# Rebalancing weight preparation between the Scalar and Vector engines around the gated linear recurrence, with a new chunk layout for its output projection

A Trainium2 kernel in raw Bass, reviewed for correctness before it was run.

## The reference

~~~python
import math
import jax, jax.numpy as jnp
from jax import lax
import numpy as np
D_MODEL = 1024
BATCH = 1
SEQ = 256
DEPTH = 2
N_MIXERS = 2
N_META = 16
RMS_EPS = 1e-6
RET_HEADS = 4
RET_QK_DIM = D_MODEL // RET_HEADS
RET_V_DIM = 2 * D_MODEL // RET_HEADS
RET_CHUNK = 128
ROPE_BASE = 10000.0
LRU_WIDTH = D_MODEL
LRU_BLOCKS = 4
LRU_BLOCK_W = LRU_WIDTH // LRU_BLOCKS
LRU_C = 8.0
LRU_CONV_W = 4
LRU_CONV_LEFT = 2
FFN_HIDDEN = 3 * D_MODEL
FFN_CONV_W = 3
FFN_CONV_LEFT = 1
N_RET = (DEPTH + 1) // 2
N_LRU = DEPTH // 2
kernel_name = "hybrid_retention_rglru_convffn_encoder"
def rmsnorm(x, g):
    xf = x.astype(jnp.float32)
    y = xf * lax.rsqrt(jnp.mean(xf * xf, axis=-1, keepdims=True) + RMS_EPS)
    return (y * g.astype(jnp.float32)).astype(x.dtype)
def dwconv(x, w, b, left):
    K, C = w.shape
    y = lax.conv_general_dilated(
        x, w.astype(x.dtype)[:, None, :], window_strides=(1,),
        padding=[(left, K - 1 - left)], dimension_numbers=("NWC", "WIO", "NWC"),
        feature_group_count=C)
    return y + b.astype(x.dtype)
def rotary(x, pos):
    d = x.shape[-1]
    inv = ROPE_BASE ** (-jnp.arange(0, d, 2, dtype=jnp.float32) / d)
    ang = pos[:, None] * inv[None, :]
    cos = jnp.cos(ang)[None, :, None, :]
    sin = jnp.sin(ang)[None, :, None, :]
    x1, x2 = x[..., : d // 2], x[..., d // 2:]
    return jnp.concatenate([x1 * cos - x2 * sin, x2 * cos + x1 * sin], axis=-1)
def retention_one_direction(q, k, v, log_gamma, include_diag):
    B, H, Tp, dk = q.shape
    dv = v.shape[-1]
    C = RET_CHUNK
    N = Tp // C
    idx = jnp.arange(C, dtype=jnp.float32)
    diff = idx[:, None] - idx[None, :]
    mask = diff >= 0 if include_diag else diff > 0
    lg = log_gamma[:, None, None]
    intra_decay = jnp.where(mask[None], jnp.exp(lg * jnp.maximum(diff, 0.0)[None]), 0.0)
    q_decay = jnp.exp(log_gamma[:, None] * (idx + 1.0)[None])[..., None]
    k_decay = jnp.exp(log_gamma[:, None] * (C - 1.0 - idx)[None])[..., None]
    chunk_decay = jnp.exp(log_gamma * C)[:, None, None]
    def to_chunks(t):
        return t.reshape(B, H, N, C, t.shape[-1]).transpose(2, 0, 1, 3, 4)
    def body(R, inp):
        qc, kc, vc = inp
        s = jnp.einsum("bhid,bhjd->bhij", qc, kc) * intra_decay
        o = jnp.einsum("bhij,bhje->bhie", s, vc) + jnp.einsum("bhid,bhde->bhie", qc, R) * q_decay
        R = chunk_decay * R + jnp.einsum("bhjd,bhje->bhde", kc * k_decay, vc)
        return R, o
    R0 = jnp.zeros((B, H, dk, dv), jnp.float32)
    _, o = lax.scan(body, R0, (to_chunks(q), to_chunks(k), to_chunks(v)))
    return o.transpose(1, 2, 0, 3, 4).reshape(B, H, Tp, dv)
def retention_mixer(h, w_in, w_out, pos):
    B, T, _ = h.shape
    proj = h @ w_in
    q, k, v, g = jnp.split(proj, [D_MODEL, 2 * D_MODEL, 4 * D_MODEL], axis=-1)
    q = rotary(q.astype(jnp.float32).reshape(B, T, RET_HEADS, RET_QK_DIM), pos)
    k = rotary(k.astype(jnp.float32).reshape(B, T, RET_HEADS, RET_QK_DIM), pos) * (RET_QK_DIM ** -0.5)
    v = v.astype(jnp.float32).reshape(B, T, RET_HEADS, RET_V_DIM)
    pad = (-T) % RET_CHUNK
    def prep(t):
        return jnp.pad(t.transpose(0, 2, 1, 3), ((0, 0), (0, 0), (pad, 0), (0, 0)))
    q, k, v = prep(q), prep(k), prep(v)
    log_gamma = jnp.log1p(-jnp.exp2(-5.0 - jnp.arange(RET_HEADS, dtype=jnp.float32)))
    fwd = retention_one_direction(q, k, v, log_gamma, True)
    flip = lambda t: jnp.flip(t, axis=2)
    bwd = flip(retention_one_direction(flip(q), flip(k), flip(v), log_gamma, False))
    o = (fwd + bwd)[:, :, pad:].transpose(0, 2, 1, 3)
    mu = jnp.mean(o, axis=-1, keepdims=True)
    var = jnp.var(o, axis=-1, keepdims=True)
    o = ((o - mu) * lax.rsqrt(var + RMS_EPS)).reshape(B, T, RET_HEADS * RET_V_DIM)
    y = jax.nn.silu(g.astype(jnp.float32)) * o
    return y.astype(h.dtype) @ w_out
def rglru_one_direction(x, w_a, b_a, w_i, b_i, lam, reverse):
    B, T, R = x.shape
    xb = x.reshape(B, T, LRU_BLOCKS, LRU_BLOCK_W)
    ga = jnp.einsum("btnd,nde->btne", xb, w_a.astype(jnp.float32)).reshape(B, T, R) + b_a.astype(jnp.float32)
    gi = jnp.einsum("btnd,nde->btne", xb, w_i.astype(jnp.float32)).reshape(B, T, R) + b_i.astype(jnp.float32)
    r = jax.nn.sigmoid(ga)
    i = jax.nn.sigmoid(gi)
    log_a = -LRU_C * r * jax.nn.softplus(-lam.astype(jnp.float32))
    a = jnp.exp(log_a)
    u = jnp.sqrt(-jnp.expm1(2.0 * log_a)) * (i * x)
    def combine(e1, e2):
        a1, b1 = e1
        a2, b2 = e2
        return a1 * a2, a2 * b1 + b2
    _, hs = lax.associative_scan(combine, (a, u), reverse=reverse, axis=1)
    return hs
def rglru_mixer(h, w_in, conv_w, conv_b, w_a, b_a, w_i, b_i, lam, w_out):
    proj = h @ w_in
    gate, xr = jnp.split(proj, 2, axis=-1)
    xr = dwconv(xr, conv_w, conv_b, LRU_CONV_LEFT).astype(jnp.float32)
    y = (rglru_one_direction(xr, w_a[0], b_a[0], w_i[0], b_i[0], lam[0], False)
         + rglru_one_direction(xr, w_a[1], b_a[1], w_i[1], b_i[1], lam[1], True))
    y = y * jax.nn.gelu(gate.astype(jnp.float32), approximate=True)
    return y.astype(h.dtype) @ w_out
def conv_ffn(h, w_in, conv_w, conv_b, w_out):
    u = dwconv(h @ w_in, conv_w, conv_b, FFN_CONV_LEFT)
    val, gate = jnp.split(u, 2, axis=-1)
    return (jax.nn.gelu(gate, approximate=True) * val) @ w_out
def setup_inputs(seed: int = 0) -> dict:
    key = jax.random.key(seed)
    ks = jax.random.split(key, 20)
    D, R, F, NB, bw = D_MODEL, LRU_WIDTH, FFN_HIDDEN, LRU_BLOCKS, LRU_BLOCK_W
    nrm = jax.random.normal
    a0 = jax.random.uniform(ks[12], (N_LRU, 2, R), jnp.float32, 0.9, 0.999)
    p = a0 ** (1.0 / LRU_C)
    lam = jnp.log(p) - jnp.log1p(-p)
    return {
        "x": nrm(ks[0], (BATCH, SEQ, D), jnp.float32),
        "meta_tokens": nrm(ks[1], (N_META, D), jnp.float32),
        "norm_gains": 1.0 + 0.05 * nrm(ks[2], (DEPTH, 4, D), jnp.float32),
        "ret_w_in": nrm(ks[3], (N_RET, D, 6 * D), jnp.float32) * D ** -0.5,
        "ret_w_out": nrm(ks[4], (N_RET, 2 * D, D), jnp.float32) * (2 * D) ** -0.5,
        "lru_w_in": nrm(ks[5], (N_LRU, D, 2 * R), jnp.float32) * D ** -0.5,
        "lru_conv_w": nrm(ks[6], (N_LRU, LRU_CONV_W, R), jnp.float32) * LRU_CONV_W ** -0.5,
        "lru_conv_b": 0.01 * nrm(ks[7], (N_LRU, R), jnp.float32),
        "lru_w_a": nrm(ks[8], (N_LRU, 2, NB, bw, bw), jnp.float32) * bw ** -0.5,
        "lru_b_a": 0.01 * nrm(ks[9], (N_LRU, 2, R), jnp.float32),
        "lru_w_i": nrm(ks[10], (N_LRU, 2, NB, bw, bw), jnp.float32) * bw ** -0.5,
        "lru_b_i": 0.01 * nrm(ks[11], (N_LRU, 2, R), jnp.float32),
        "lru_lambda": lam,
        "lru_w_out": nrm(ks[13], (N_LRU, R, D), jnp.float32) * R ** -0.5,
        "ffn_w_in": nrm(ks[14], (DEPTH, D, 2 * F), jnp.float32) * D ** -0.5,
        "ffn_conv_w": nrm(ks[15], (DEPTH, FFN_CONV_W, 2 * F), jnp.float32) * FFN_CONV_W ** -0.5,
        "ffn_conv_b": 0.01 * nrm(ks[16], (DEPTH, 2 * F), jnp.float32),
        "ffn_w_out": nrm(ks[17], (DEPTH, F, D), jnp.float32) * F ** -0.5,
    }
def reference(x, meta_tokens, norm_gains, ret_w_in, ret_w_out, lru_w_in, lru_conv_w,
              lru_conv_b, lru_w_a, lru_b_a, lru_w_i, lru_b_i, lru_lambda, lru_w_out,
              ffn_w_in, ffn_conv_w, ffn_conv_b, ffn_w_out):
    B = x.shape[0]
    meta = jnp.broadcast_to(meta_tokens.astype(x.dtype)[None], (B, N_META, D_MODEL))
    h = jnp.concatenate([meta, x], axis=1)
    pos = jnp.arange(h.shape[1], dtype=jnp.float32)
    for i in range(DEPTH):
        g = norm_gains[i]
        j = i // N_MIXERS
        a = rmsnorm(h, g[0])
        if i % N_MIXERS == 0:
            m = retention_mixer(a, ret_w_in[j], ret_w_out[j], pos)
        else:
            m = rglru_mixer(a, lru_w_in[j], lru_conv_w[j], lru_conv_b[j], lru_w_a[j],
                            lru_b_a[j], lru_w_i[j], lru_b_i[j], lru_lambda[j], lru_w_out[j])
        h = h + rmsnorm(m, g[1])
        f = conv_ffn(rmsnorm(h, g[2]), ffn_w_in[i], ffn_conv_w[i], ffn_conv_b[i], ffn_w_out[i])
        h = h + rmsnorm(f, g[3])
    return h[:, N_META:]
_drawn_inputs = setup_inputs
def setup_inputs(seed=0):
    import zlib
    import numpy as np
    out = dict(_drawn_inputs(seed))
    spreads = {}
    factors = {'lru_b_a': 45.412, 'lru_b_i': 27.139, 'ffn_conv_b': 3.056}
    for name, (base, spread) in spreads.items():
        noise = np.random.default_rng([zlib.crc32(name.encode()), seed]).standard_normal(out[name].shape)
        drawn = base * np.exp(spread * noise) if base else spread * noise
        out[name] = __import__('jax').numpy.asarray(drawn.astype(out[name].dtype))
    for name, factor in factors.items():
        out[name] = (out[name] * factor).astype(out[name].dtype)
    return out
~~~

## The kernel before

This version passed the check below.

Parts that the change does not touch are left out, as marked.

~~~python
from contextlib import ExitStack
import concourse.bass as bass
from concourse import mybir
import numpy as np
F32 = mybir.dt.float32
F16 = mybir.dt.float16
ALU = mybir.AluOpType
ACTF = mybir.ActivationFunctionType
AX_X = mybir.AxisListType.X
P = 128
BANK = 512
EPS = 1e-6
W_SCALE = 2.0 ** 6
A_SCALE = 2.0 ** 4
UNSCALE = 1.0 / (W_SCALE * A_SCALE)
D = 1024
SEQ = 256
META = 16
T = SEQ + META
DT = D // P
HEADS = 4
FFN = 3 * D
FT = FFN // P
LRU_TAPS, LRU_LEFT = 4, 2
LRU_BLOCKS = 4
TOK_TILES = [(0, P), (P, P), (2 * P, T - 2 * P)]
NTT = len(TOK_TILES)
HEAD_V = 2 * D // HEADS
DECAY_W = 2 * P + T
KC = 8
CW = 512
SUB = 4
RET_IN = [3 * h for h in range(HEADS)]
RET_OUT = 3 * HEADS
FFN_CHUNKS = 2 * FFN // CW
FFN_OUT_K = FFN // (KC * P)
# ... lines 37 to 42 left out
CHUNKS = FFN1_OUT + 2 * FFN_OUT_K
def ffn_out(layer, n):
    return FFN1_OUT + n if layer else FFN0_OUT + n + (2 if n >= FFN_OUT_K else 0)
def used(c, q=SUB - 1):
    return SUB * (c - (2 if c > GW1 else 0)) + q + 1
def before(c):
    return c - (4 if c in (GW1 + 1, GW1 + 2) else 2)
RET_OUT_ORDER = [(0, 0), (0, 1), (1, 0), (1, 1)]
_order = ([("pre", 0)] + [("head", h) for h in range(HEADS)] + [("post", 0)]
          + [(w, i) for i in (1, 2) for w in ("pre", "post")] + [("pre", 3)])
ESTIMATE = {which: n + 1 for n, which in enumerate(_order)}
MEAN = {which: n + 1 for n, which in enumerate(w for w in _order if w[0] != "head")}
Y_FFN = [HEADS, HEADS + FFN_CHUNKS + 4]
Y_LRU = HEADS + FFN_CHUNKS
PAR_ROWS = [8 * DT, 88, 4 * FT, 4 * FT, 4 * FT, 4 * FT]
PAR_COL = [0, 0, 88, 88 + 4 * FT, 88 + 8 * FT, 88 + 12 * FT]
# ... lines 59 to 62 left out
def build(nc, x, meta, gains, ret_w_in, ret_w_out, lru_w_in, lru_conv_w, lru_conv_b, lru_w_a, lru_b_a,
# ... lines 64 to 66 left out
    with ctx:
        def sb(name, shape, dt=F32):
            return ctx.enter_context(nc.sbuf_tensor(name, shape, dt))
        def sem(name):
            return ctx.enter_context(nc.semaphore(name))
# ... lines 72 to 158 left out
        ps = ctx.enter_context(nc.psum_tensor("ps", [P, 8, BANK], F32))
        X, Y = 0, 4
        GATE_SET = [X, Y, X, Y, Y, X, Y, X]
        STAT = X
        STAT_IN = Y + 3
        GAINS = Y + 3
        PARAMS = Y + 3
        H_ROW = [X + 2, X + 3, Y + 2, Y + 3]
        GN = X + 3
        def gain(norm, dt):
            return gains_sb[:, norm * DT + dt:norm * DT + dt + 1]
        LC, LB, LBA, LBI, LL = 0, 32, 40, 56, 72
# ... lines 171 to 270 left out
        pool_step = sem("pool_step")
        def landed(c):
            gates = sum(g <= c and g % 2 == c % 2 for g in (GW0, GW1))
            return 32 * (c // 2 + 1) + 32 * gates
        def flat(w, c, q):
            return w[c % 2][:, 2 * q:2 * q + 2, :].rearrange("p a b -> p (a b)")
        def part(w, gw, c, q):
# ... lines 278 to 280 left out
        def _(sp):
# ... lines 282 to 286 left out
            sp.dma_start(*gain_load).then_inc(gain_landed, 16)
            def load(c, pieces, i=0):
                s = c % 2
                for half in range(2):
                    if c >= 2:
                        sp.wait_ge(wlo_made, SUB * (c - 2) + 2 * half + 2 + 2 * SUB * i)
                    views = pieces(half)
                    for dst, src in views:
                        sp.dma_start(dst, src).then_inc(w_landed[s][half], max(16, 32 // len(views)))
            def rows(w, k0, half):
                k = k0 + half * KC // 2
                return w.rearrange("(k p) n -> p k n", p=P)[:, k:k + KC // 2, :]
            def half_slot(c, half):
                return stage[c % 2][:, half * KC // 2:(half + 1) * KC // 2, :]
            def load_plain(c, w, k0, n0):
                load(c, lambda half: [(half_slot(c, half), rows(w, k0, half)[:, :, n0:n0 + CW])])
            def load_pair(c, w, n0, n1, i=0):
                def columns(half, n):
                    return rows(w, 0, half)[:, :, n:n + CW // 2] if isinstance(i, int) and i == 0 else \
                        rows(w, 0, half)[:, :, bass.ds(i * CW + n, CW // 2)]
                load(c, lambda half: [(half_slot(c, half)[:, :, 0:CW // 2], columns(half, n0)),
                                      (half_slot(c, half)[:, :, CW // 2:CW], columns(half, n1))], i)
            def load_gates(c, block0):
                def pieces(half):
                    n = block0 + half
                    to = half_slot(c, half).rearrange("p a b -> p (a b)").rearrange(
                        "p (d g k e) -> p d g k e", d=2, g=2, k=2)
                    return [(to[:, d, g, :, :], w[0, d, n].rearrange("(k p) e -> p k e", p=P))
                            for g, w in enumerate((lru_w_a, lru_w_i)) for d in range(2)]
                load(c, pieces)
            wi, wo = ret_w_in[0], ret_w_out[0]
            for h in range(HEADS):
                load_pair(RET_IN[h], wi, h * 2 * P, D + h * 2 * P)
                if h == 0:
# ... lines 321 to 328 left out
            for n, (half, kg) in enumerate(RET_OUT_ORDER):
                load_plain(RET_OUT + n, wo, kg * KC, half * CW)
            def load_ffn(layer, first_in):
                with sp.Fori(0, FFN_CHUNKS // 2) as i:
                    for b in range(2):
                        load_pair(first_in + b, ffn_w_in[layer], b * 2 * P, FFN + b * 2 * P, i)
                for n in range(2 * FFN_OUT_K):
                    if (layer, n) == (0, FFN_OUT_K):
                        load_gates(GW0, 0)
                        load_gates(GW1, 2)
                    load_plain(ffn_out(layer, n), ffn_w_out[layer], (n % FFN_OUT_K) * KC,
                               n // FFN_OUT_K * CW)
            load_ffn(0, FFN0_IN)
            for c, n0 in ((XR0, D), (XR1, D + CW), (GT0, 0), (GT1, CW)):
                load_plain(c, lru_w_in[0], 0, n0)
            for n in range(2):
                load(LRU_OUT + n, lambda half: [(
                    half_slot(LRU_OUT + n, half),
                    lru_w_out[0].rearrange("(k p) n -> p k n", p=P)[:, 4 * n:4 * n + 4, half * CW:(half + 1) * CW])])
            load_ffn(1, FFN1_IN)
            sp.wait_ge(h_new, 3 * DT)
            sp.dma_start(g_row, gains[1, 3, :].partition_broadcast(P)).then_inc(g_row_landed, 16)
            for b in range(4):
                sp.wait_ge(fin_out, b + 1)
                tt, half = b // 2, b % 2
                sp.dma_start(out[0, tt * P:(tt + 1) * P, half * BANK:(half + 1) * BANK],
                             fin[:, tt, half * BANK:(half + 1) * BANK]).then_inc(stored, 16)
            sp.wait_ge(stored, 64)
        @block.scalar
        def _(act):
            def prep(c, q, i=0):
                act.wait_ge(w_landed[c % 2][q // 2], landed(c) + 32 * i)
                if c in (GW0, GW1):
                    act.wait_ge(fylo_made, FFN_CHUNKS)
                elif c >= 2:
                    act.wait_ge(w_used, used(before(c), q) + 2 * SUB * i)
                act.activation(part(w_hi, gw_hi, c, q), flat(stage, c, q), ACTF.Copy,
                               scale=W_SCALE).then_inc(whi_made, 1)
            def estimate(bank, t0, up, n_up, n):
                act.wait_ge(up, n_up)
# ... lines 369 to 372 left out
            def load_estimate_table():
                act.activation(est_warm[:], eps_sb[:], ACTF.Abs_reciprocal_sqrt)
            def norm_input(i, t0, preps={}):
                for dt in range(DT):
                    if i == 0:
# ... lines 378 to 380 left out
                    act.activation(a_hi[:, dt, t0:T], hT[:, dt, t0:T], ACTF.Copy,
                                   scale=gain(2 * i, dt)).then_inc(ahi_made, 1)
                    act.activation(sq[:, dt, t0:T], hT[:, dt, t0:T], ACTF.Square).then_inc(h_sq, 1)
                    if dt in preps:
                        prep(0, preps[dt])
            def estimate_input(i, t0):
                estimate(STAT_IN, t0, ms_up, MEAN[("pre", i)], ESTIMATE[("pre", i)])
            def out_squares(c, i, half, t0, q=SUB - 1):
                act.wait_ge(w_used, used(c, q))
                for n in range(4):
                    act.activation(sq[:, half * 4 + n, t0:T], ps[:, (X, Y)[half] + n, t0:T], ACTF.Square,
                                   scale=UNSCALE).then_inc(m_sq, 1)
            act.wait_ge(eps_set, 1)
            load_estimate_table()
            act.wait_ge(gain_ready, 1)
            norm_input(0, 0, {3: 0, 5: 1})
            for c, q in ((0, 2), (0, 3), (1, 0), (1, 1)):
                prep(c, q)
            estimate_input(0, 0)
            prep(1, 2)
            prep(1, 3)
            def head_y(h):
                act.wait_ge(y_raw, h + 1)
                act.activation(y_hi[:, 4 * h:4 * h + 4, :], oT, ACTF.Copy).then_inc(yhi_made, 1)
            for h in range(HEADS):
                c = RET_IN[h]
                prep(c + 2, 0)
                prep(c + 2, 1)
                act.wait_ge(rot_done, h + 1)
                if h:
                    act.wait_ge(s_up, h)
# ... lines 412 to 441 left out
                if h:
                    act.wait_ge(yhi_made, h)
                    act.wait_ge(ylo_made, h)
                for n in range(4):
                    act.activation(oT[:, n, :], ps[:, Y + n, 0:T], ACTF.Copy, scale=1.0 / A_SCALE ** 2)
# ... lines 447 to 523 left out
            def gates(n):
                blk, d, s = n // 2, n % 2, GATE_SET[n]
                act.wait_ge(gates_up, n + 1)
                for to, base, first in ((lr, LBA, s), (li, LBI, s + 2)):
                    for m in range(2):
                        last = act.activation(to[blk][:, d, m, :], ps[:, first + m, 0:T], ACTF.Sigmoid,
                                              scale=UNSCALE, bias=lpar(base, d * DT + 2 * blk + m))
                last.then_inc(r_out, 1)
# ... lines 532 to 551 left out
            def lru_y(blk):
                act.wait_ge(ly_raw, blk + 1)
                act.activation(y_hi[:, 2 * blk:2 * blk + 2, :], xc[:, 2 * blk:2 * blk + 2, :],
                               ACTF.Copy).then_inc(yhi_made, 1)
            def x_high(k):
                act.wait_ge(x_conv, k + 1)
                act.activation(xc_hi[k], xc[:, 4 * k:4 * k + 4, :], ACTF.Copy).then_inc(xhi_made, 1)
            for q in range(2):
                prep(GT0, q)
            x_high(0)
            for q in (2, 3):
                prep(GT0, q)
            prep(GT1, 0)
            prep(GT1, 1)
            gates(0)
            gates(1)
            gates(2)
            x_high(1)
            gates(3)
            prep(GT1, 2)
            prep(GT1, 3)
            for rates_or_root in (block_rates, block_root):
                for blk in (0, 1):
                    rates_or_root(blk)
            gate_gelu(0)
            for q in range(SUB):
                gates(4 + q)
                prep(LRU_OUT, q)
            lru_y(0)
            lru_y(1)
            for rates_or_root in (block_rates, block_root):
                for blk in (2, 3):
                    rates_or_root(blk)
            gate_gelu(1)
            lru_y(2)
            lru_y(3)
            for q in range(SUB):
                prep(LRU_OUT + 1, q)
            for q in range(SUB):
                prep(LRU_OUT + 2, q)
            load_estimate_table()
            out_squares(LRU_OUT + 1, 2, 0, T0_LRU_OUT, 1)
            out_squares(LRU_OUT + 1, 2, 1, T0_LRU_OUT)
            estimate(STAT, T0_LRU_OUT, ms_up, MEAN[("post", 2)], ESTIMATE[("post", 2)])
            norm_input(3, T0_LRU_OUT)
            for q in range(SUB):
                prep(LRU_OUT + 3, q)
                if q == 1:
                    estimate_input(3, T0_LRU_OUT)
            ffn_in(1, FFN1_IN)
            for n in range(2 * FFN_OUT_K):
                c = FFN1_OUT + n
                if c + 2 < CHUNKS:
                    for q in range(SUB):
                        if (n, q) not in ((0, 0), (0, 1)):
                            prep(c + 2, q)
                if n == 2 * FFN_OUT_K - 2:
                    load_estimate_table()
                if n in (FFN_OUT_K, 2 * FFN_OUT_K - 1):
                    half = n // FFN_OUT_K - (n == FFN_OUT_K)
                    act.wait_ge(w_used, used(FFN1_OUT + (half + 1) * FFN_OUT_K - 1))
                    for tt in range(2):
                        b = 2 * half + tt
# ... lines 615 to 622 left out
        def _(dve):
            step = [0]
            def mark(ins):
                step[0] += 1
                ins.then_inc(dve_step, 1)
                return step[0]
            def after(n):
                dve.wait_ge(dve_step, n)
            def link(ins):
                after(mark(ins))
            def prep(c, q, i=0):
                dve.wait_ge(whi_made, SUB * c + q + 1 + 2 * SUB * i)
                if c in (GW0, GW1):
                    dve.wait_ge(fylo_made, FFN_CHUNKS)
                elif c >= 2:
                    dve.wait_ge(w_used, used(before(c), q) + 2 * SUB * i)
                dve.scalar_tensor_tensor(out=part(w_lo, gw_lo, c, q), in0=flat(stage, c, q),
                                         scalar=W_SCALE, in1=part(w_hi, gw_hi, c, q), op0=ALU.mult,
                                         op1=ALU.subtract).then_inc(wlo_made, 1)
            def rsqrt(to, bank, t0, n):
                dve.wait_ge(rs_est, n)
                link(dve.tensor_tensor(rs1[:, t0:T], rs0[:, t0:T], rs0[:, t0:T], ALU.mult))
                link(dve.scalar_tensor_tensor(out=rs1[:, t0:T], in0=ps[:, bank, t0:T], scalar=EPS,
                                              in1=rs1[:, t0:T], op0=ALU.add, op1=ALU.mult))
                dve.scalar_tensor_tensor(out=to[:, t0:T], in0=rs1[:, t0:T], scalar=3.0, in1=rs0[:, t0:T],
                                         op0=ALU.subtract, op1=ALU.mult).then_inc(rs_made, 1)
                dve.wait_ge(rs_made, n)
            def rsqrt_input(i, t0):
                rsqrt(rs_in, STAT_IN, t0, ESTIMATE[("pre", i)])
            def norm_low(i, dt, t0):
                dve.wait_ge(ahi_made, i * DT + dt + 1)
                dve.scalar_tensor_tensor(out=a_lo[:, dt, t0:T], in0=hT[:, dt, t0:T], scalar=gain(2 * i, dt),
                                         in1=a_hi[:, dt, t0:T], op0=ALU.mult,
                                         op1=ALU.subtract).then_inc(alo_made, 1)
            def out_scale(i, half, t0):
                for n in range(4):
                    dt = half * 4 + n
                    dve.wait_ge(m_sq, i * DT + dt + 1)
                    last = dve.tensor_scalar(mT[:, dt, t0:T], ps[:, (X, Y)[half] + n, t0:T],
                                             gain(2 * i + 1, dt), None, ALU.mult)
                last.then_inc(m_scaled, 1)
            def residual(i, t0):
# ... lines 665 to 680 left out
            norms = gains_sb.rearrange("p (i w d) -> p i w d", w=2, d=DT)
            dve.tensor_scalar(norms[:, :, 0, :], norms[:, :, 0, :], A_SCALE, None, ALU.mult)
            dve.tensor_scalar(norms[:, :, 1, :], norms[:, :, 1, :], -UNSCALE / 2, None,
                              ALU.mult).then_inc(gain_ready, 1)
            for dt in range(DT):
# ... lines 686 to 709 left out
            def head_low(h):
                dve.wait_ge(yhi_made, h + 1)
                dve.tensor_tensor(y_lo[:, 4 * h:4 * h + 4, :], oT, y_hi[:, 4 * h:4 * h + 4, :],
                                  ALU.subtract).then_inc(ylo_made, 1)
            def parameters():
                dve.wait_ge(par_up, 1)
# ... lines 716 to 732 left out
            def lru_rates():
# ... lines 734 to 746 left out
                dve.tensor_scalar(spc[:, 0, :], z2, 4.0, None, ALU.mult)
                dve.tensor_scalar(spc[:, 1, :], z2, -8.0, None, ALU.mult).then_inc(par_ready, 1)
            cos = rope_sb[:, 0:1, :].to_broadcast([P, 2, T])
            sin = rope_sb[:, 1:2, :].to_broadcast([P, 2, T])
            for h in range(HEADS):
                c = RET_IN[h]
                qk = ps[:, X:X + 4, 0:T].rearrange("p (g x) t -> p x g t", x=2)
                rot = rotq.rearrange("p (g x) t -> p x g t", x=2)
                dve.wait_ge(w_used, used(c))
                prods = [mark(dve.tensor_tensor(to, qk[:, x], by, ALU.mult)) for to, x, by in (
                    (rot[:, 0], 0, cos), (rotp[:, 0], 1, sin), (rot[:, 1], 1, cos), (rotp[:, 1], 0, sin))]
# ... lines 758 to 765 left out
                prep(c + 2, 2)
                dve.wait_ge(w_used, used(c + 1))
                times_rs(vT, Y).then_inc(v_out, 1)
                prep(c + 2, 3)
# ... lines 770 to 796 left out
                prep(c + 3, 1)
                dve.wait_ge(w_used, used(c + 2))
                times_rs(gT, X).then_inc(g_out, 1)
                prep(c + 3, 2)
# ... lines 801 to 821 left out
            def ffn_chunk(layer, first_in, i, b):
                t0 = ffn_first(layer)
                c, s = first_in + b, (X, Y)[b]
                n0 = layer * FFN_CHUNKS + b + 2 * i
                dve.wait_ge(w_used, used(c) + 2 * SUB * i)
                times_rs(u_in[b], s, t0).then_inc(u_out, 1)
                prep(c + 2, 0, i)
# ... lines 829 to 862 left out
            for k, c in ((0, XR0), (1, XR1)):
                dve.wait_ge(w_used, used(c))
                times_rs(x_raw[k], (X, Y)[k]).then_inc(x_out, 1)
                if k == 0:
                    prep(XR1, 2)
                    prep(XR1, 3)
                else:
                    prep(GT0, 0)
                    prep(GT0, 1)
                dve.wait_ge(x_mid, k + 1)
                taps = [t for t in range(LRU_TAPS) if t != LRU_LEFT]
                done = {}
                for t in taps:
                    sh = t - LRU_LEFT
                    a, b = max(0, -sh), T - max(0, sh)
                    for n in range(4):
                        j = 4 * k + n
                        if n in done:
                            after(done[n])
                        last = dve.scalar_tensor_tensor(
                            out=xc[:, j, a:b], in0=x_raw[k][:, n, a + sh:b + sh], scalar=lpar(LC, t * DT + j),
                            in1=xc[:, j, a:b], op0=ALU.mult, op1=ALU.add)
                        if t != taps[-1]:
                            done[n] = mark(last)
                last.then_inc(x_conv, 1)
                dve.wait_ge(xhi_made, k + 1)
                dve.tensor_tensor(xc_lo[k], xc[:, 4 * k:4 * k + 4, :], xc_hi[k],
                                  ALU.subtract).then_inc(xlo_made, 1)
            for c, q in ((GT0, 2), (GT0, 3), (GT1, 0), (GT1, 1), (GT1, 2), (GT1, 3)):
                prep(c, q)
            def lru_v(blk):
                dve.wait_ge(half_up, blk + 1)
                link(dve.scalar_tensor_tensor(out=l_prod, in0=lr[blk], scalar=1.0, in1=la[blk], op0=ALU.add,
                                              op1=ALU.mult))
                link(dve.scalar_tensor_tensor(out=la[blk], in0=l_prod, scalar=2.0, in1=la[blk],
                                              op0=ALU.subtract, op1=ALU.mult))
            def lru_a(blk):
                dve.wait_ge(root, blk + 1)
                return mark(dve.tensor_scalar(lr[blk], la[blk], -2.0, -1.0, ALU.mult, ALU.add))
            def lru_scan(blk):
                lru_a(blk)
                dve.wait_ge(ix_made, blk + 1)
                link(dve.scalar_tensor_tensor(out=li[blk], in0=la[blk], scalar=-2.0, in1=li[blk],
                                              op0=ALU.mult, op1=ALU.mult))
                for d, h in ((0, hf), (1, hb)):
                    for m in range(2):
                        way = slice(None, None, 1 - 2 * d)
                        last = dve.tensor_tensor_scan(h[:, 2 * blk + m, way], lr[blk][:, d, m, way],
                                                      li[blk][:, d, m, way], 0.0, ALU.mult, ALU.add)
                last.then_inc(scanned, 1)
            def lru_y(blk):
                two = slice(2 * blk, 2 * blk + 2)
                gg = ggel[blk // 2][:, 2 * (blk % 2):2 * (blk % 2) + 2, :]
                dve.wait_ge(both, blk + 1)
                dve.wait_ge(gt_gelu, blk // 2 + 1)
                dve.tensor_tensor(xc[:, two, :], hf[:, two, :], gg, ALU.mult).then_inc(ly_raw, 1)
            def lru_y_low(blk):
                two = slice(2 * blk, 2 * blk + 2)
                dve.wait_ge(yhi_made, Y_LRU + blk + 1)
                dve.tensor_tensor(y_lo[:, two, :], xc[:, two, :], y_hi[:, two, :],
                                  ALU.subtract).then_inc(ylo_made, 1)
            lru_v(0)
            lru_v(1)
            dve.wait_ge(w_used, used(GT0))
            times_rs(ggel[0], X).then_inc(gt_out, 1)
            lru_scan(0)
            lru_scan(1)
            prep(LRU_OUT, 0)
            lru_y(0)
            lru_y(1)
            for q in range(1, SUB):
                prep(LRU_OUT, q)
            lru_y_low(0)
            lru_y_low(1)
            lru_v(2)
            dve.wait_ge(w_used, used(GT1))
            times_rs(ggel[1], Y).then_inc(gt_out, 1)
            lru_v(3)
            def add_scans(blk):
                two = slice(2 * blk, 2 * blk + 2)
                dve.wait_ge(scanned, blk + 1)
                dve.tensor_tensor(hf[:, two, :], hf[:, two, :], hb[:, two, :], ALU.add).then_inc(both, 1)
            lru_scan(2)
            add_scans(2)
            lru_y(2)
            lru_scan(3)
            lru_y_low(2)
            add_scans(3)
            lru_y(3)
            lru_y_low(3)
            for q in range(SUB):
                prep(LRU_OUT + 1, q)
            for q in range(SUB):
                prep(LRU_OUT + 2, q)
            out_scale(2, 0, T0_LRU_OUT)
            out_scale(2, 1, T0_LRU_OUT)
            residual(2, T0_LRU_OUT)
            for q in range(SUB):
                prep(LRU_OUT + 3, q)
                if q == 1:
                    rsqrt_input(3, T0_LRU_OUT)
            ffn_in(1, FFN1_IN)
            for n in range(2 * FFN_OUT_K):
                c = FFN1_OUT + n
                if c + 2 < CHUNKS:
                    for q in range(SUB):
                        prep(c + 2, q)
# ... lines 970 to 1087 left out
        def _(pe):
            def three(o, w_h, w_l, x_h, x_l, start, stop):
                pe.matmul(o, w_h, x_h, start=start, stop=False)
                pe.matmul(o, w_h, x_l, start=False, stop=False)
                return pe.matmul(o, w_l, x_h, start=False, stop=stop)
            def chunk(c, banks, xh, xl, k0, t0, first=True, last=True, need=None, i=0, stat=None, bank3=None):
                s = c % 2
                for k in range(KC):
                    if k % 2 == 0:
                        pe.wait_ge(wlo_made, SUB * c + k // 2 + 1 + 2 * SUB * i)
                    if need:
                        need(k0 + k)
# ... lines 1100 to 1108 left out
                    if k % 2 == 1:
                        mm.then_inc(w_used, 1)
            def normed(i):
                return lambda k: pe.wait_ge(alo_made, i * DT + k + 1)
            def mean_input(i, t0):
                def issue():
# ... lines 1115 to 1118 left out
            def stat_in_read(i):
                return lambda: pe.wait_ge(rs_made, ESTIMATE[("pre", i)])
            def mean_output(i, t0):
                pe.wait_ge(m_scaled, 2 * i + 1)
                pe.wait_ge(sum_m, i + 1)
                pe.matmul(ps[:, STAT, t0:T], ones_sb[:, 0, :], sq_sum[:, t0:T], start=True, stop=False)
                for dt in range(4, DT):
                    pe.wait_ge(m_sq, i * DT + dt + 1)
                    mm = pe.matmul(ps[:, STAT, t0:T], ones_sb[:, 0, :], sq[:, dt, t0:T], start=False,
                                   stop=dt == DT - 1)
                mm.then_inc(ms_up, 1)
            pe.wait_ge(x_landed, 5 * 16)
            pe.wait_ge(gain_landed, 16)
            pe.transpose(ps[:, GAINS, 0:8 * DT], prow[0:8 * DT, 0, :],
                         ident_sb[0:8 * DT, 0:8 * DT]).then_inc(gain_up, 1)
            for dt in range(DT):
                if dt == GAINS:
                    pe.wait_ge(gain_ready, 1)
                for n, (t0, t) in enumerate(TOK_TILES):
                    mm = pe.transpose(ps[:, dt, t0:t0 + t], x_in[0:t, n, dt * P:(dt + 1) * P],
                                      ident_sb[0:t, 0:t])
                mm.then_inc(xT_up, 1)
            pe.wait_ge(const_landed, 16)
            def head_norm(h, bank):
                pe.wait_ge(o_sq, h + 1)
                for e in range(4):
                    mm = pe.matmul(ps[:, bank, 0:T], ones_sb[:, 1, :], osq[:, e, :], start=e == 0, stop=e == 3)
                mm.then_inc(gn_up, 1)
            for h in range(HEADS):
                c = RET_IN[h]
# ... lines 1149 to 1160 left out
                for n, (m0, m) in enumerate(TOK_TILES):
                    for k in range(2):
                        key = slice(m0, m0 + m)
                        mm = three(ps[0:m, X + n, 0:T], qk_hi[:, 2 + k, key], qk_lo[:, 2 + k, key],
                                   qk_hi[:, k, :], qk_lo[:, k, :], k == 0, k == 1)
                mm.then_inc(s_up, 1)
                pe.wait_ge(v_out, h + 1)
                for n, (m0, m) in enumerate(TOK_TILES):
                    for e in range(4):
                        mm = pe.transpose(ps[0:m, Y + n, e * P:(e + 1) * P], vT[:, e, m0:m0 + m], ident_sb[:])
                mm.then_inc(vt_up, 1)
                if h == 0:
                    pe.wait_ge(par_landed, 16 * len(param_loads))
                    for t in range(1, 6):
                        rows = PAR_ROWS[t]
                        mm = pe.transpose(ps[:, PARAMS, PAR_COL[t]:PAR_COL[t] + rows], prow[0:rows, t, :],
                                          ident_sb[0:rows, 0:rows])
                    mm.then_inc(par_up, 1)
                pe.wait_ge(s_dec, h + 1)
                if h:
# ... lines 1181 to 1187 left out
                for e in range(4):
                    col = slice(e * P, (e + 1) * P)
                    for n, (m0, m) in enumerate(TOK_TILES):
                        mm = three(ps[:, Y + e, 0:T], v_hi[0:m, n, col], v_lo[0:m, n, col],
                                   s_hi[0:m, n, :], s_lo[0:m, n, :], n == 0, n == NTT - 1)
                mm.then_inc(o_up, 1)
            def heads(k):
                pe.wait_ge(ylo_made, k // 4 + 1)
            c = RET_OUT
            pe.wait_ge(g_out, HEADS)
            chunk(c, X, y_hi, y_lo, 0, 0, last=False, need=heads)
            head_norm(HEADS - 1, Y)
            chunk(c + 1, X, y_hi, y_lo, KC, 0, first=False, need=heads)
            chunk(c + 2, Y, y_hi, y_lo, 0, 0, last=False)
            chunk(c + 3, Y, y_hi, y_lo, KC, 0, first=False)
            mean_output(0, 0)
            def ffn_in(layer, first_in, i_sub):
# ... lines 1205 to 1211 left out
            def gated(layer):
                return lambda k: pe.wait_ge(fylo_made, layer * FFN_CHUNKS + k // 2 + 1)
            ffn_in(0, FFN0_IN, 1)
            for n in range(2 * FFN_OUT_K):
                half, kg = divmod(n, FFN_OUT_K)
                if kg == 0:
                    pe.wait_ge(u_out, FFN_CHUNKS - 1 + half)
                chunk(ffn_out(0, n), (X, Y)[half], y_hi, y_lo, kg * KC, 0, kg == 0, kg == FFN_OUT_K - 1,
                      need=gated(0) if half == 0 else None)
            mean_output(1, 0)
            def lru_gates(k, free):
                wh, wl = [v[k].rearrange("p (q g k e) -> p q g k e", q=4, g=2, k=2) for v in (gw_hi, gw_lo)]
                for q in range(4):
# ... lines 1225 to 1228 left out
                    for g in range(2):
                        for m in range(2):
                            for kk in range(2):
                                col = slice(m * P, (m + 1) * P)
                                mm = three(ps[:, s + 2 * g + m, 0:T], wh[:, q, g, kk, col],
                                           wl[:, q, g, kk, col], xc_hi[k][:, b2 + kk, :],
                                           xc_lo[k][:, b2 + kk, :], kk == 0, kk == 1)
                    mm.then_inc(gates_up, 1)
            chunk(XR0, X, a_hi, a_lo, 0, 0, need=normed(2), stat=mean_input(2, 0))
            chunk(XR1, Y, a_hi, a_lo, 0, 0, bank3=stat_in_read(2))
            pe.wait_ge(xlo_made, 1)
            lru_gates(0, [(x_out, 1), (x_out, 2), (r_out, 1), (r_out, 2)])
            pe.wait_ge(r_out, 3)
            chunk(GT0, X, a_hi, a_lo, 0, 0)
            pe.wait_ge(xlo_made, 2)
            lru_gates(1, [(r_out, 4), (gt_out, 1), (r_out, 5), (r_out, 6)])
            pe.wait_ge(r_out, 7)
            chunk(GT1, Y, a_hi, a_lo, 0, 0)
            pe.wait_ge(r_out, 8)
            for n in range(2):
                for half in range(2):
                    if (n, half) == (0, 1):
                        pe.wait_ge(gt_out, 2)
                    c = LRU_OUT + n
                    for kk in range(4):
                        k = 4 * n + kk
                        if k % 2 == 0:
                            pe.wait_ge(wlo_made, SUB * c + 2 * half + kk // 2 + 1)
                            pe.wait_ge(ylo_made, HEADS + k // 2 + 1)
                        for m in range(4):
                            col = slice(m * P, (m + 1) * P)
                            mm = three(ps[:, (X, Y)[half] + m, T0_LRU_OUT:T], w_hi[c % 2][:, 4 * half + kk, col],
                                       w_lo[c % 2][:, 4 * half + kk, col], y_hi[:, k, T0_LRU_OUT:T],
                                       y_lo[:, k, T0_LRU_OUT:T], k == 0, k == 7)
                        if k % 2 == 1:
                            mm.then_inc(w_used, 1)
            mean_output(2, T0_LRU_OUT)
            ffn_in(1, FFN1_IN, 3)
            pe.wait_ge(u_out, 2 * FFN_CHUNKS)
            for b in range(4):
                tt, half = b // 2, b % 2
                for n in range(4):
                    t0 = META + tt * P
                    mm = pe.transpose(ps[:, H_ROW[b], n * P:(n + 1) * P], hT[:, half * 4 + n, t0:t0 + P],
                                      ident_sb[:])
            mm.then_inc(hrow_up, 1)
            for n in range(2 * FFN_OUT_K):
                c, (half, kg) = FFN1_OUT + n, divmod(n, FFN_OUT_K)
                for k in range(KC):
                    if k % 2 == 0:
                        pe.wait_ge(wlo_made, SUB * c + k // 2 + 1)
                    if half == 0:
                        gated(1)(kg * KC + k)
                    wh, wl = w_hi[c % 2][:, k, :], w_lo[c % 2][:, k, :]
                    for tt in range(2):
                        tok = slice(META + tt * P, META + (tt + 1) * P)
                        yh, yl = y_hi[:, kg * KC + k, tok], y_lo[:, kg * KC + k, tok]
                        o = ps[:, (X, Y)[half] + tt, :]
                        start, stop = kg == 0 and k == 0, kg == FFN_OUT_K - 1 and k == KC - 1
                        pe.matmul(o, yh, wh, start=start, stop=False)
                        pe.matmul(o, yh, wl, start=False, stop=False)
                        mm = pe.matmul(o, yl, wh, start=False, stop=stop)
                    if k % 2 == 1:
                        mm.then_inc(w_used, 1)
_INS = ["x", "meta_tokens", "norm_gains", "ret_w_in", "ret_w_out", "lru_w_in", "lru_conv_w", "lru_conv_b",
        "lru_w_a", "lru_b_a", "lru_w_i", "lru_b_i", "lru_lambda", "lru_w_out", "ffn_w_in", "ffn_conv_w",
        "ffn_conv_b", "ffn_w_out"]
def constants():
# ... lines 1297 to 1299 left out
    ones[:, 1] = 1.0 / HEAD_V
    d = D // HEADS
    inv = np.float32(10000.0) ** (-np.arange(0, d, 2, dtype=np.float32) / np.float32(d))
    ang = np.arange(T, dtype=np.float32)[None, :] * inv[:, None]
    rope = np.stack([np.cos(ang), np.sin(ang)], 1).astype(np.float32) * np.float32(-0.5 * UNSCALE * A_SCALE)
    away = np.abs(np.arange(DECAY_W)[None, :] - 2 * P - np.arange(P)[:, None]).astype(np.float64)
    log_gamma = np.log1p(-np.exp2(-5.0 - np.arange(HEADS)))
    decay = np.exp(log_gamma[None, :, None] * away[:, None, :]) * d ** -0.5 / A_SCALE
    return {"ident": ident, "ones": ones, "rope": rope, "decay": decay.astype(np.float32)}
def kernel(**inputs):
    import concourse.bacc as bacc
# ... lines 1311 to 1314 left out
    for name, a in named.items():
        arrays[f"in_{name}"] = a
        args.append(nc.dram_tensor(f"in_{name}", a.shape, mybir.dt.from_np(a.dtype), kind="ExternalInput").ap())
    args.append(nc.dram_tensor("out", (1, SEQ, D), F32, kind="ExternalOutput").ap())
# ... lines 1319 to 1322 left out
~~~

## The change

The change shortens the stretch around the RG-LRU output projection. Each quarter of the `lru_w_out` chunks now holds two input rows for one half of the output columns, so TensorE can consume block `blk` as soon as `lru_y_low(blk)` is done. Four high-part conversions move from ScalarE to VectorE through `prep_both`. The remaining preparations, `lru_v(1)` and `lru_y_low(2)` are reordered to fill waiting time on both engines.

~~~diff
--- before.py
+++ after.py
@@ -341,11 +341,14 @@
             load_ffn(0, FFN0_IN)
             for c, n0 in ((XR0, D), (XR1, D + CW), (GT0, 0), (GT1, CW)):
                 load_plain(c, lru_w_in[0], 0, n0)
             for n in range(2):
-                load(LRU_OUT + n, lambda half: [(
-                    half_slot(LRU_OUT + n, half),
-                    lru_w_out[0].rearrange("(k p) n -> p k n", p=P)[:, 4 * n:4 * n + 4, half * CW:(half + 1) * CW])])
+                def pieces(half):
+                    k = 4 * n + 2 * half
+                    rows_k = lru_w_out[0].rearrange("(k p) n -> p k n", p=P)[:, k:k + 2, :]
+                    to = half_slot(LRU_OUT + n, half)
+                    return [(to[:, 2 * m:2 * m + 2, :], rows_k[:, :, m * CW:(m + 1) * CW]) for m in range(2)]
+                load(LRU_OUT + n, pieces)
             load_ffn(1, FFN1_IN)
             sp.wait_ge(h_new, 3 * DT)
             sp.dma_start(g_row, gains[1, 3, :].partition_broadcast(P)).then_inc(g_row_landed, 16)
             for b in range(4):
@@ -392,9 +395,9 @@
                                    scale=UNSCALE).then_inc(m_sq, 1)
             act.wait_ge(eps_set, 1)
             load_estimate_table()
             act.wait_ge(gain_ready, 1)
-            norm_input(0, 0, {3: 0, 5: 1})
+            norm_input(0, 0, {2: 0, 5: 1})
             for c, q in ((0, 2), (0, 3), (1, 0), (1, 1)):
                 prep(c, q)
             estimate_input(0, 0)
             prep(1, 2)
@@ -567,31 +570,32 @@
             gates(1)
             gates(2)
             x_high(1)
             gates(3)
-            prep(GT1, 2)
-            prep(GT1, 3)
             for rates_or_root in (block_rates, block_root):
                 for blk in (0, 1):
                     rates_or_root(blk)
             gate_gelu(0)
             for q in range(SUB):
                 gates(4 + q)
-                prep(LRU_OUT, q)
+                if q < 2:
+                    prep(LRU_OUT, q)
             lru_y(0)
             lru_y(1)
             for rates_or_root in (block_rates, block_root):
                 for blk in (2, 3):
                     rates_or_root(blk)
+            prep(LRU_OUT + 1, 0)
             gate_gelu(1)
+            prep(LRU_OUT + 1, 1)
+            prep(LRU_OUT + 1, 2)
             lru_y(2)
+            prep(LRU_OUT + 1, 3)
             lru_y(3)
-            for q in range(SUB):
-                prep(LRU_OUT + 1, q)
             for q in range(SUB):
                 prep(LRU_OUT + 2, q)
             load_estimate_table()
-            out_squares(LRU_OUT + 1, 2, 0, T0_LRU_OUT, 1)
+            out_squares(LRU_OUT + 1, 2, 0, T0_LRU_OUT, 2)
             out_squares(LRU_OUT + 1, 2, 1, T0_LRU_OUT)
             estimate(STAT, T0_LRU_OUT, ms_up, MEAN[("post", 2)], ESTIMATE[("post", 2)])
             norm_input(3, T0_LRU_OUT)
             for q in range(SUB):
@@ -638,8 +642,14 @@
                     dve.wait_ge(w_used, used(before(c), q) + 2 * SUB * i)
                 dve.scalar_tensor_tensor(out=part(w_lo, gw_lo, c, q), in0=flat(stage, c, q),
                                          scalar=W_SCALE, in1=part(w_hi, gw_hi, c, q), op0=ALU.mult,
                                          op1=ALU.subtract).then_inc(wlo_made, 1)
+            def prep_both(c, q):
+                dve.wait_ge(w_landed[c % 2][q // 2], landed(c))
+                dve.wait_ge(w_used, used(before(c), q))
+                dve.tensor_scalar(flat(w_hi, c, q), flat(stage, c, q), W_SCALE, None,
+                                  ALU.mult).then_inc(whi_made, 1)
+                prep(c, q)
             def rsqrt(to, bank, t0, n):
                 dve.wait_ge(rs_est, n)
                 link(dve.tensor_tensor(rs1[:, t0:T], rs0[:, t0:T], rs0[:, t0:T], ALU.mult))
                 link(dve.scalar_tensor_tensor(out=rs1[:, t0:T], in0=ps[:, bank, t0:T], scalar=EPS,
@@ -887,10 +897,12 @@
                 last.then_inc(x_conv, 1)
                 dve.wait_ge(xhi_made, k + 1)
                 dve.tensor_tensor(xc_lo[k], xc[:, 4 * k:4 * k + 4, :], xc_hi[k],
                                   ALU.subtract).then_inc(xlo_made, 1)
-            for c, q in ((GT0, 2), (GT0, 3), (GT1, 0), (GT1, 1), (GT1, 2), (GT1, 3)):
+            for c, q in ((GT0, 2), (GT0, 3), (GT1, 0), (GT1, 1)):
                 prep(c, q)
+            prep_both(GT1, 2)
+            prep_both(GT1, 3)
             def lru_v(blk):
                 dve.wait_ge(half_up, blk + 1)
                 link(dve.scalar_tensor_tensor(out=l_prod, in0=lr[blk], scalar=1.0, in1=la[blk], op0=ALU.add,
                                               op1=ALU.mult))
@@ -921,18 +933,19 @@
                 dve.wait_ge(yhi_made, Y_LRU + blk + 1)
                 dve.tensor_tensor(y_lo[:, two, :], xc[:, two, :], y_hi[:, two, :],
                                   ALU.subtract).then_inc(ylo_made, 1)
             lru_v(0)
-            lru_v(1)
             dve.wait_ge(w_used, used(GT0))
             times_rs(ggel[0], X).then_inc(gt_out, 1)
+            lru_v(1)
             lru_scan(0)
             lru_scan(1)
             prep(LRU_OUT, 0)
             lru_y(0)
             lru_y(1)
-            for q in range(1, SUB):
-                prep(LRU_OUT, q)
+            prep(LRU_OUT, 1)
+            prep_both(LRU_OUT, 2)
+            prep_both(LRU_OUT, 3)
             lru_y_low(0)
             lru_y_low(1)
             lru_v(2)
             dve.wait_ge(w_used, used(GT1))
@@ -944,15 +957,17 @@
                 dve.tensor_tensor(hf[:, two, :], hf[:, two, :], hb[:, two, :], ALU.add).then_inc(both, 1)
             lru_scan(2)
             add_scans(2)
             lru_y(2)
+            prep(LRU_OUT + 1, 0)
+            lru_y_low(2)
             lru_scan(3)
-            lru_y_low(2)
+            prep(LRU_OUT + 1, 1)
             add_scans(3)
             lru_y(3)
+            prep(LRU_OUT + 1, 2)
             lru_y_low(3)
-            for q in range(SUB):
-                prep(LRU_OUT + 1, q)
+            prep(LRU_OUT + 1, 3)
             for q in range(SUB):
                 prep(LRU_OUT + 2, q)
             out_scale(2, 0, T0_LRU_OUT)
             out_scale(2, 1, T0_LRU_OUT)
@@ -1244,25 +1259,24 @@
             lru_gates(1, [(r_out, 4), (gt_out, 1), (r_out, 5), (r_out, 6)])
             pe.wait_ge(r_out, 7)
             chunk(GT1, Y, a_hi, a_lo, 0, 0)
             pe.wait_ge(r_out, 8)
-            for n in range(2):
+            for blk in range(LRU_BLOCKS):
+                c = LRU_OUT + blk // 2
+                pe.wait_ge(ylo_made, HEADS + blk + 1)
                 for half in range(2):
-                    if (n, half) == (0, 1):
+                    q = 2 * (blk % 2) + half
+                    if (blk, half) == (0, 1):
                         pe.wait_ge(gt_out, 2)
-                    c = LRU_OUT + n
-                    for kk in range(4):
-                        k = 4 * n + kk
-                        if k % 2 == 0:
-                            pe.wait_ge(wlo_made, SUB * c + 2 * half + kk // 2 + 1)
-                            pe.wait_ge(ylo_made, HEADS + k // 2 + 1)
+                    pe.wait_ge(wlo_made, SUB * c + q + 1)
+                    for kk in range(2):
+                        k = 2 * blk + kk
                         for m in range(4):
                             col = slice(m * P, (m + 1) * P)
-                            mm = three(ps[:, (X, Y)[half] + m, T0_LRU_OUT:T], w_hi[c % 2][:, 4 * half + kk, col],
-                                       w_lo[c % 2][:, 4 * half + kk, col], y_hi[:, k, T0_LRU_OUT:T],
-                                       y_lo[:, k, T0_LRU_OUT:T], k == 0, k == 7)
-                        if k % 2 == 1:
-                            mm.then_inc(w_used, 1)
+                            mm = three(ps[:, (X, Y)[half] + m, T0_LRU_OUT:T], w_hi[c % 2][:, 2 * q + kk, col],
+                                       w_lo[c % 2][:, 2 * q + kk, col], y_hi[:, k, T0_LRU_OUT:T],
+                                       y_lo[:, k, T0_LRU_OUT:T], k == 0, k == DT - 1)
+                    mm.then_inc(w_used, 1)
             mean_output(2, T0_LRU_OUT)
             ffn_in(1, FFN1_IN, 3)
             pe.wait_ge(u_out, 2 * FFN_CHUNKS)
             for b in range(4):
~~~

## The check

The check is the build for the chip, then a run in the instruction-level simulator with its race detector on. The run must end, and the outputs must be finite and agree with the reference within bounds. The ways it can end:

A. it passes
B. a data race: two accesses to the same memory (SBUF, PSUM or DRAM) that nothing orders, a PSUM bank conflict among them
C. a semaphore race: a wait that different increments can meet, or an increment or clear that is not ordered with a wait and can change what the wait sees
D. deadlock or hang: instructions wait on each other for ever, whether the build finds the cycle, the simulator stops, or the run times out
E. NaN or inf turns up in an output or on the way
F. wrong values: finite, but they differ from the reference by more than the check allows
G. a read of memory that was never written or still holds another tile's data, or an access out of bounds
H. the build refuses the kernel: no space, an operand or instruction that the hardware rules do not allow, or a check of the builder such as low-precision accumulation
I. the chip stops the program with an error

## The review, before the run

Chunk numbers come from the load order: XR0=36, XR1=37, GT0=38, GT1=39, LRU_OUT=40 and 41, FFN1_IN=42. Lines 532 to 551 (`block_rates`, `block_root`, `gate_gelu`) are not shown.

**`whi_made`, the main risk.** In the part shown, ScalarE alone raised this counter before, in (c, q) order, so `whi_made >= SUB*c+q+1` named one quarter. Now `prep_both` raises it from VectorE too. The meaning survives only if every ScalarE increment for a later quarter is ordered after VectorE's increments.

- GT1 quarters 2 and 3 are counts 159 and 160. VectorE has already waited for 158. The next ScalarE increment is `prep(LRU_OUT, 0)`, after `gate_gelu(0)`. That function must wait for `gt_out` 1, since it consumes `ggel[0]`. VectorE raises `gt_out` after both `prep_both(GT1, ..)` calls. Ordered.
- LRU_OUT quarters 2 and 3 are counts 163 and 164. The next ScalarE increment is `prep(LRU_OUT + 1, 0)`, meant to be 165, and it stands before `gate_gelu(1)`. ScalarE's last visible wait on VectorE before it is `act.wait_ge(ly_raw, blk + 1)` in `lru_y(1)`. VectorE satisfies that in its own `lru_y(1)`, before `prep(LRU_OUT, 1)` and both `prep_both(LRU_OUT, ..)` calls.
- The waits inside `prep(41, 0)` do not help. `w_used >= used(39, 0)` = 149 comes from the GT1 matmuls. `w_landed[1][0]` follows SP's wait for `wlo_made` 4*39+2 = 158. Neither depends on chunk 40.
- `block_rates(2..3)` and `block_root(2..3)` work on ScalarE's own gate results. A reused buffer would not tie them to chunk 40's weight quarters.

So with the count at 162, VectorE's `wait >= 163` in `prep(LRU_OUT, 2)` can be met by its own `tensor_scalar` or by ScalarE's (41, 0). In the second case the subtraction reads a `w_hi` quarter still being written. By likely timing ScalarE is later, because it has two blocks of activations to run, so values would probably be right. A detector that demands ordering would still object. This place deserves the least trust. After `gate_gelu(1)`, `gt_out` 2 would give the order.

**Stage and weight slots.** `prep_both` waits for `w_landed` at `landed(c)` and `w_used` at `used(before(c), q)`, the conditions ScalarE used. SP refills a half only after `wlo_made` covers both its quarters. The read after write inside `prep_both` uses the completion count. ScalarE overwrites (41, 2) only after `used(39, 2)`, which follows VectorE's write. Safe apart from the issue above.

**New load layout.** Half `h` of chunk n, piece m, holds rows 4n+2h+{0,1} and column half m, in quarter q=2h+m. TensorE uses q=2*(blk%2)+half and k=2*blk+kk, the same rows and columns. Two pieces at 16 each still give 32 per half. The closure is called at once. Safe.

**PSUM.** X and Y groups are interleaved but lie in different banks. `start` occurs once per bank at k=0 and `stop` at k=7. X is free after `r_out` 8, and Y after `gt_out` 2 at (0, 1). X finishes at q=2 of chunk 41, matching `out_squares(LRU_OUT + 1, 2, 0, T0_LRU_OUT, 2)`; Y finishes at q=3. Safe.

**Counts.** `w_used` still rises four times per chunk, in q order. `wlo_made` is still raised by VectorE alone, in order. `ylo_made` HEADS+blk+1 matches `lru_y_low`. Safe.

**Deadlock.** VectorE's `prep(41, 2)` needs ScalarE's third quarter, issued before ScalarE `lru_y(2)`. `lru_y_low(3)` needs ScalarE `lru_y(3)`, which follows `prep(41, 3)` and GT1's use. `gt_out` 2 needs no LRU_OUT matmul. No cycle found. Moving chunk 0's first preparation to dt 2 waits only on a DMA.

**Numerics and build.** `w_lo` is taken from the `w_hi` actually written, so an engine's rounding is corrected. `l_prod` is guarded by `link`. `tensor_scalar` from fp32 to fp16 in SBUF is ordinary.

Chances: A 32%, B 6%, C 54%, D 3%, E 1%, F 2%, G 1%, H 1%, I 0%.
Forecast: C

## The result

The version failed with a semaphore race.

~~~text
SemaphoreRace: Activation (I-1203) increments semaphore 109:whi_made from 164 to 165 and is not ordered after DVE (I-2543)'s wait for it >= 163, which can be met by DVE (I-2541) (incremented it to 163) and also by this update: on hardware the wait may pass after either.
~~~

## The repair

A later version passed the same check. Against the failing version:

~~~diff
--- before.py
+++ after.py
@@ -569,27 +569,29 @@
             gates(0)
             gates(1)
             gates(2)
             x_high(1)
             gates(3)
             for rates_or_root in (block_rates, block_root):
                 for blk in (0, 1):
                     rates_or_root(blk)
             gate_gelu(0)
+            act.wait_ge(wlo_made, SUB * (GT1 + 1))
             for q in range(SUB):
                 gates(4 + q)
                 if q < 2:
                     prep(LRU_OUT, q)
             lru_y(0)
             lru_y(1)
             for rates_or_root in (block_rates, block_root):
                 for blk in (2, 3):
                     rates_or_root(blk)
+            act.wait_ge(wlo_made, SUB * (LRU_OUT + 1))
             prep(LRU_OUT + 1, 0)
             gate_gelu(1)
             prep(LRU_OUT + 1, 1)
             prep(LRU_OUT + 1, 2)
             lru_y(2)
             prep(LRU_OUT + 1, 3)
             lru_y(3)
             for q in range(SUB):
                 prep(LRU_OUT + 2, q)
~~~

## Which parts matter

Each of these was run through the same check:

- only the part of the repair at lines 578 to 578 (from `for q in range(SUB):`) of the failing version: failed with a semaphore race, as before
- only the part of the repair at lines 587 to 587 (from `prep(LRU_OUT + 1, 0)`) of the failing version: passed the check

## Why

The fault is a counter with two producers and no order between them at one point. The change moves some high-part conversions to VectorE through `prep_both`, which ends in `ALU.mult).then_inc(whi_made, 1)` and then calls `prep(c, q)`. That `prep` opens with `dve.wait_ge(whi_made, SUB * c + q + 1 + 2 * SUB * i)`. In the lines shown, ScalarE alone raised `whi_made` before, in (c, q) order, so the total named one quarter. Now the total names a quarter only if ScalarE cannot raise the counter for a later quarter too early.

LRU_OUT is chunk 40, counted from the load order and `SUB = 4`.

- ScalarE's `prep(LRU_OUT, 0)` and `prep(LRU_OUT, 1)` give 161 and 162. VectorE's own `prep(LRU_OUT, 1)` waits for 162.
- `prep_both(LRU_OUT, 2)` raises the count to 163 and waits for 4*40+2+1 = 163.
- `prep_both(LRU_OUT, 3)` raises it to 164 and waits for 164.
- ScalarE's next increment is `prep(LRU_OUT + 1, 0)`, meant to be 165.

The totals 163, 164 and 165 are the values in the message. ScalarE's update went from 164 to 165, while VectorE's wait for 163 had VectorE's own increment as its intended cause. In the simulated run ScalarE came last, so the count went up in the intended order. Nothing enforces that.

ScalarE's last visible dependence on VectorE before that increment is `act.wait_ge(ly_raw, blk + 1)` in `lru_y(1)`. VectorE satisfies it before either `prep_both(LRU_OUT, ..)`. The waits inside ScalarE's `prep(41, 0)` concern the landed load and the `w_used` count for chunk 39, not chunk 40. So from 162, ScalarE's update can also make 163. VectorE's `scalar_tensor_tensor` may then start before its `tensor_scalar` has finished writing the same `w_hi` quarter. By the same arithmetic, from 163 it can make 164 for quarter 3.

The repair that matters is `act.wait_ge(wlo_made, SUB * (LRU_OUT + 1))` before `prep(LRU_OUT + 1, 0)`. Only VectorE raises `wlo_made` in the lines shown. The value 164 is reached when the subtraction of chunk 40, quarter 3 completes, after both doubtful waits have passed. ScalarE's increment is then ordered after them, and only VectorE's increments can meet them. This is a cure and not a silencing, because it adds the missing order. The run with this part alone passed the check, so it also makes no deadlock.

The other added line, `act.wait_ge(wlo_made, SUB * (GT1 + 1))`, waits for 160 and guards the two `prep_both(GT1, ..)` calls. Alone it failed with a semaphore race as before, and the passing run did without it, so it has nothing to do with this failure. Some existing order must already cover GT1. `gate_gelu(0)` waiting for `gt_out` is the likely one, but its body is left out and the runs do not settle it. Whether moving `prep(LRU_OUT + 1, 0)` behind `gate_gelu(1)` would also have served is not run.

## On a chip

It could do harm: a wait met by the wrong increment lets the subtraction follow its own engine's write of `w_hi` unwaited. The Trainium skill's VectorE page states that a same-engine read after write without a semaphore can return stale data, so `w_lo` could be wrong with no error raised. It needs ScalarE to finish its block 2 and 3 work and `prep(LRU_OUT + 1, 0)` before VectorE's conversion completes; how often that happens, and whether this pair of instructions would then read stale bytes, is not run.

## The review in hindsight

The review forecast C and named the exact pair: VectorE's wait for 163 in `prep(LRU_OUT, 2)` and ScalarE's increment from `prep(LRU_OUT + 1, 0)`. The deciding step was to ask, for each VectorE increment of `whi_made`, which wait holds back ScalarE's next one. That led to `act.wait_ge(ly_raw, blk + 1)` in `lru_y(1)` as ScalarE's last visible wait, and to seeing that VectorE satisfies it too early. It then ruled out the waits inside `prep(41, 0)` with numbers, and did not accept likely timing as order.

Its treatment of GT1 as ordered rested on `gate_gelu(0)`, whose body is left out. The passing run without the GT1 wait supports the conclusion, though not that particular reason. One small gap is that it worked out only the wait for 163; the wait for 164 in quarter 3 is open to the same increment.

## What to carry to other kernels

When a change lets a second engine raise a counter that one engine raised before, a wait for a total no longer names an event by itself. For each wait, list every increment that could supply the missing count, and find the wait that keeps the later producer's next increment behind it. Where there is none, let that producer first wait on a counter that only the other engine raises, with a value reached after the doubtful wait, and check that the new wait closes no cycle; here one such line was enough to pass the check. The intended order appearing in a simulated run does not show that anything enforces it.
